# A change to a kernel

A Trainium2 kernel in Tile. Each change is traced through the code before it is run; then its result is given, and at the end why.

## The inputs

From the reference program:

~~~python
D_MODEL = 1024
BATCH = 1
SEQ = 512
DEPTH = 2
N_MIXERS = 2
EPS = 1e-6
NEG_INF = -1e30
HG_HEADS = 8
HG_DK = 128
HG_DV = D_MODEL // HG_HEADS
HG_CHUNK = 64
NSA_HEADS = 16
NSA_KV = 4
NSA_GROUP = NSA_HEADS // NSA_KV
NSA_HD = D_MODEL // NSA_HEADS
CMP_LEN = 32
CMP_STRIDE = 16
SEL_LEN = 64
SEL_TOPK = 16
WINDOW = 512
Q_BLOCK = 32
FORCED_SCORE = 1e4
D_FF = 2816
CONV_W = 3
DEPTH_2 = 1
FFN_RES_WEIGHT = 0.5
CONV_DIM = D_MODEL
CONV_K = 3
GLA_HEADS = 4
GLA_DK = D_MODEL // 2 // GLA_HEADS
GLA_DV = D_MODEL // GLA_HEADS
GLA_QK = GLA_HEADS * GLA_DK
GLA_V = GLA_HEADS * GLA_DV
GATE_RANK = 16
GATE_TAU = 16.0
CHUNK = 64
IN_SIZES = (CONV_DIM, CONV_DIM, CONV_DIM, GLA_QK, GLA_QK, GLA_V, GATE_RANK, GLA_V, D_MODEL, D_MODEL)
IN_COLS = sum(IN_SIZES)
SPLIT_POINTS = tuple(int(s) for s in np.cumsum(IN_SIZES)[:-1])
_drawn_inputs = setup_inputs
def setup_inputs(seed=0):
    out = dict(first_inputs(seed))
    for name, value in second_inputs(seed + 1).items():
        if name != "x":
            out[name + "_2"] = value
    return out
def setup_inputs(seed=0):
    import zlib
    import numpy as np
    out = dict(_drawn_inputs(seed))
    spreads = {}
    factors = {'norm_mix': 4.277,
     'norm_ffn': 4.864,
     'hg_gnorm': 8.0,
     'nsa_cmp_pe': 4.323,
     'ffn_conv_b': 7.454,
     'norm_ffn1_g_2': 5.104,
     'norm_mix_g_2': 2.9,
     'gate_b_2': 4.664,
     'gla_norm_g_2': 96.659,
     'norm_ffn2_g_2': 36.008,
     'final_norm_g_2': 20.286}
    for name, (base, spread) in spreads.items():
        noise = np.random.default_rng([zlib.crc32(name.encode()), seed]).standard_normal(out[name].shape)
        drawn = base * np.exp(spread * noise) if base else spread * noise
        out[name] = __import__('jax').numpy.asarray(drawn.astype(out[name].dtype))
    for name, factor in factors.items():
        out[name] = (out[name] * factor).astype(out[name].dtype)
    return out
~~~

## The kernel

This version passes the check below. Parts that the changes do not touch are left out, as marked.

~~~python
import heapq
from contextlib import ExitStack
import numpy as np
import concourse.bacc as bacc
import concourse.bass as bass
import concourse.tile as tile
from concourse import mybir
from concourse.bass_utils import run_bass_kernel_spmd
from concourse.masks import make_identity
F32 = mybir.dt.float32
F32R = mybir.dt.float32r
I32 = mybir.dt.int32
AF = mybir.ActivationFunctionType
OP = mybir.AluOpType
AX = mybir.AxisListType
# ... lines 16 to 23 left out
RAW_BUFS, HL_BUFS, W2_BUFS = 2, 3, 10
# ... lines 25 to 31 left out
class Weave:
# ... lines 33 to 37 left out
    def spawn(self, gen, delay=0.0):
        task = Task(gen)
        self.n += 1
        heapq.heappush(self.q, (self.t + delay, self.n, task))
        return task
# ... lines 43 to 54 left out
    def pe(self, c):
        self.t += c
        if not self.busy:
            while self.q and self.q[0][0] <= self.t:
                self._run(heapq.heappop(self.q)[2])
    def wait(self, task):
        assert not self.busy
        while not task.done:
            i = next(i for i, e in enumerate(self.q) if e[2] is task)
            self.q[i] = self.q[-1]
            self.q.pop()
            heapq.heapify(self.q)
            if self._run(task):
                i = min((e for e in self.q if e[2] is not task), key=lambda e: (e[0], e[1]))
                self.q.remove(i)
                heapq.heapify(self.q)
                self._run(i[2])
    def wait_in(self, task):
        while not task.done:
            yield None
class Builder:
# ... lines 76 to 78 left out
        self.I = I
        self.out = out
        self.wv = Weave()
# ... lines 82 to 85 left out
    def mark(self, name):
        if MARKS is not None:
            n = self.nc.get_next_instruction_name()
            MARKS.append((int("".join(c for c in str(n) if c.isdigit())), name))
    def t(self, shape, tag, bufs=1, dt=F32):
        self.nm += 1
        return self.sb.tile(shape, dt, name=f"{tag}_{self.nm}", tag=tag, bufs=bufs)
    def big(self, tag, dt=F32):
        return self.t([128, 8, 512], tag, 1, dt)
    def w2(self, dt=F32):
        return self.t([128, 512], "w2", W2_BUFS, dt)
    def pg(self, shape=None):
        self.nm += 1
        return self.ps.tile(shape or [128, 512], F32, name=f"pg_{self.nm}", tag="g", bufs=4)
    def pa(self, i, shape=None):
        self.nm += 1
        return self.ps.tile(shape or [128, 512], F32, name=f"pa{i}_{self.nm}", tag=f"a{i}", bufs=1)
    def w_init(self, blocks):
# ... lines 104 to 108 left out
        self.w_hold = False
        self.w_held = []
# ... lines 111 to 120 left out
    def w_split(self, i, slow=True):
# ... lines 122 to 124 left out
        while i != self.w_split_i:
            yield None
        _, _, nk, _, ncol = self.wb[i]
        raw = self.w_raw.pop(i)
        h = self.t([128, nk, ncol], "wh", HL_BUFS, F32R)
        l = self.t([128, nk, ncol], "wl", HL_BUFS, F32R)
        self.w_hl[i] = (h, l)
        step = max(1, 512 // ncol)
        for k in range(0, nk, step):
            e = min(nk, k + step)
            nc.scalar.activation(h[:, k:e], raw[:, k:e], AF.Copy)
            nc.vector.tensor_tensor(l[:, k:e], raw[:, k:e], h[:, k:e].bitcast(F32), op=OP.subtract)
            if slow:
                yield 1.4
        self.w_split_i += 1
        self.w_dma()
    def w_start(self):
        self.w_dma()
        self.w_dma()
        for i in range(HL_BUFS):
            self.w_task[i] = self.wv.spawn(self.w_split(i))
    def w_get(self, want):
        i = self.w_use_i
        assert self.wb[i][1:] == want[1:] and str(self.wb[i][0]) == str(want[0]), (self.wb[i], want)
        self.w_use_i += 1
        self.wv.wait(self.w_task.pop(i))
        return self.w_hl.pop(i)
    def w_done(self, delay=0.7):
        i = self.w_done_i + HL_BUFS
        self.w_done_i += 1
        if i < len(self.wb):
            if self.w_hold:
# ... lines 157 to 167 stand in the diff
        mm(o, wh, xl, start=False, stop=False)
        mm(o, wl, xh, start=False, stop=last)
    def fm(self, X, jobs, halves=False, kint=False, waits=(), last_delay=0.7):
        xh, xl = X
        got = {}
        parts = HALVES if halves else FULL
        for i, (lo, hi) in enumerate(parts):
            n = hi - lo
            if halves and i < len(waits):
                self.wv.wait(waits[i])
            for jb, (b, ev) in enumerate(jobs):
                if jb not in got:
                    got[jb] = self.w_get(b)
                h, l = got[jb]
                nk, ncol = b[2], b[4]
                mts = [(m, min(128, ncol - m * 128)) for m in range((ncol + 127) // 128)]
                groups = [mts] if kint else [[m] for m in mts]
                for grp in groups:
                    pss = [self.pg() for _ in grp]
                    for k in range(nk):
                        for (m, mw), p in zip(grp, pss):
                            c = slice(m * 128, m * 128 + mw)
                            self.mm3(p[:mw, :n], h[:, k, c], l[:, k, c], xh[:, k, lo:hi], xl[:, k, lo:hi],
                                     k == 0, k == nk - 1)
                            self.wv.pe(3 * n * 0.000424)
                    for (m, mw), p in zip(grp, pss):
                        ev(m, p, lo, hi)
                if i == len(parts) - 1:
                    self.w_done(last_delay if jb == len(jobs) - 1 else 0.7)
    def tm(self, X, jobs, halves=False, waits=()):
# ... lines 198 to 203 left out
        for i, (j, t) in enumerate(order):
            if halves and i % (2 * nj) == 0 and i // (2 * nj) < len(waits):
                self.wv.wait(waits[i // (2 * nj)])
            b, ev = jobs[j]
# ... lines 208 to 211 left out
            p = self.pg()
            for k in range(nk):
                tk = slice(t * 128, t * 128 + 128)
                mm = self.nc.tensor.matmul
                mm(p[:, :n], xh[:, k, tk], h[:, k, :], start=k == 0, stop=False)
                mm(p[:, :n], xh[:, k, tk], l[:, k, :], start=False, stop=False)
                mm(p[:, :n], xl[:, k, tk], h[:, k, :], start=False, stop=k == nk - 1)
                self.wv.pe(3 * n * 0.000424)
            ev(t, p)
            if t == 3:
                self.w_done()
    def split(self, h, l, src, engine="act"):
        if engine == "act":
            self.nc.scalar.activation(h, src, AF.Copy)
        else:
            self.nc.vector.tensor_copy(h, src)
        self.nc.vector.tensor_tensor(l, src, h.bitcast(F32), op=OP.subtract)
    def norm_new(self, double=None):
        self.n_double = double
        self.n_acc = [[self.w2() for _ in range(KT - NPE + 1)] for _ in range(1 if double is None else 2)]
    def norm_add(self, k, lo, hi):
        nc = self.nc
        for i, acc in enumerate(self.n_acc):
            sc = 1.0 if i == 0 else self.n_double[:, k:k + 1]
            x = self.x[:, k, lo:hi]
            if k == 0 or k >= NPE:
                sq = acc[0 if k == 0 else k - NPE + 1]
                nc.scalar.activation(sq[:, lo:hi], x, AF.Square, scale=sc)
            else:
                sq = self.w2()
                nc.scalar.activation(sq[:, lo:hi], x, AF.Square, scale=sc)
                nc.gpsimd.tensor_tensor(acc[0][:, lo:hi], acc[0][:, lo:hi], sq[:, lo:hi], op=OP.add)
    def norm_sum(self, lo, hi, ps, accs):
        mm = self.nc.tensor.matmul
        for j in range(lo // 128, hi // 128):
            c = slice(j * 128, j * 128 + 128)
            for i, acc in enumerate(accs):
                mm(ps[:, c], acc[:, c], self.ones, start=i == 0, stop=i == len(accs) - 1)
                self.wv.pe(0.22)
    def rstd(self, ps, lo, hi):
# ... lines 252 to 254 left out
        sums = ps.rearrange("p (j m) -> p j m", m=128)[:, a:b, 0]
        nc.scalar.activation(r[:, a:b], sums, AF.Sqrt, bias=self.eps, scale=1.0 / D)
        nc.vector.reciprocal(r[:, a:b], r[:, a:b])
        return r
    def bcast(self, ps, r, lo, hi):
        for j in range(lo // 128, hi // 128):
            self.nc.tensor.matmul(ps[:, j * 128:j * 128 + 128], r[:, j:j + 1].to_broadcast([128, 128]),
                                  self.ident, start=True, stop=True)
            self.wv.pe(0.22)
    def norm_outs(self, X, lo, hi, steps):
        nc = self.nc
        pend = None
        for k in range(KT + 1):
# ... lines 268 to 277 left out
            if pend is not None:
                pk, pt, psh = pend
                xl, ph = X[1][:, pk, lo:hi], X[0][:, pk, lo:hi].bitcast(F32)
# ... lines 281 to 286 left out
            if k < KT:
                pend = (k, t1, sh)
    def norm_half(self, X, lo, hi, gs, sh=None, prev=None):
# ... lines 290 to 307 left out
        if prev is not None:
            yield from self.wv.wait_in(prev)
# ... lines 310 to 327 left out
        self.ident = self.t([128, 128], "ident")
# ... lines 329 to 333 left out
    def params(self):
        I, nc = self.I, self.nc
# ... lines 336 to 348 left out
        for gi, g in enumerate(groups):
            n = sum(m for _, m in g)
            st = self.t([128, 128], "pst", 1)
# ... lines 352 to 417 left out
        tiles = []
# ... lines 419 to 444 left out
    def resid(self, first_mt, scale, norm):
        nc = self.nc
        def ev(m, p, lo, hi):
            mt = first_mt + m
            x = self.x[:, mt, lo:hi]
            sc = scale if isinstance(scale, float) else scale[:, mt:mt + 1]
            if scale == 1.0 and isinstance(scale, float):
                nc.vector.tensor_tensor(x, p[:, :hi - lo], x, op=OP.add)
            else:
                nc.vector.scalar_tensor_tensor(x, p[:, :hi - lo], sc, x, op0=OP.mult, op1=OP.add)
            if norm:
                self.norm_add(mt, lo, hi)
        return ev
    def out_proj(self, X, blocks, scale, norm=True, after_half=None, kint_first=True, nhalf=None):
# ... lines 459 to 467 left out
        def ev(m, p, lo, hi):
            base(m, p, lo, hi)
            if m == 1:
                after_half(lo, hi)
        jobs[-1] = (b, ev)
        self.fm(X, jobs, halves=True, last_delay=W_DELAY)
    def norm_to(self, gs, sh=None, double=None, tags=("hTh", "hTl")):
        st = {}
# ... lines 476 to 480 left out
    def next_norm(self, gs, sh=None, tags=("hTh", "hTl")):
        X = self.norm_tiles(tags)
# ... lines 483 to 508 left out
    def hg_core(self, pair, v, o, B, done, gated, gain):
        nc, mm = self.nc, self.nc.tensor.matmul
        par = pair % 2
        st = []
# ... lines 513 to 556 left out
        for a, s in enumerate(st):
# ... lines 558 to 576 left out
            po = self.pa(3)
# ... lines 578 to 610 left out
    def hgrn(self, X, waits):
        nc = self.nc
        w = self.I["hg_w_in"][0]
        blk = lambda c: (w, 0, 8, c, 256)
# ... lines 615 to 617 left out
        def ev_v(i):
            def ev(t, p):
                nc.scalar.activation(v[:, t, i * 256:i * 256 + 256], p[:, :256], AF.Copy)
# ... lines 621 to 625 left out
        def pair_qf(pair, first=False):
            if pair >= 2:
                self.wv.wait(tasks[pair - 2])
            base = (pair % 2) * 6
            def ev_q(m, p, lo, hi):
                nc.scalar.activation(sl(base + m * 3)[:, lo:hi], p[:, :hi - lo], AF.Copy)
# ... lines 632 to 641 left out
            def core():
                if prev is not None:
                    yield from self.wv.wait_in(prev)
# ... lines 645 to 657 left out
        def ev_g(i):
            def ev(m, p, lo, hi):
                h = i * 2 + m
                if h in done:
                    s_ = self.w2()
                    nc.scalar.activation(s_, p, AF.Silu)
                    nc.vector.scalar_tensor_tensor(o[:, h, :], o[:, h, :], gain, s_, op0=OP.mult, op1=OP.mult)
                else:
                    gated.add(h)
                    nc.scalar.activation(o[:, h, :], p, AF.Silu)
# ... lines 668 to 671 left out
        for t in tasks:
            self.wv.wait(t)
# ... lines 674 to 685 left out
    def ffn(self, X, waits, up, down, scale, after, conv=None):
# ... lines 687 to 689 left out
        for r, (a, b) in enumerate(self.ROUNDS):
            self.mark('  up%d' % r)
            mh, ml = self.big("b0", F32R), self.big("b1", F32R)
            for t in range(a, b, 2):
                act = {}
                edge = {}
                def ev_a(m, p, lo, hi):
# ... lines 697 to 703 left out
                    if conv is None:
# ... lines 705 to 708 left out
                    nc.scalar.activation(c[:, lo:hi], p[:, :n], AF.Identity, scale=w(2), bias=cb[:, f:f + 1])
                    for j, d in ((1, 1), (0, 2)):
                        nc.vector.scalar_tensor_tensor(c[:, lo + d:hi], p[:, :n - d], w(j), c[:, lo + d:hi],
                                                       op0=OP.mult, op1=OP.add)
                    if lo:
                        e = edge[m]
                        nc.vector.scalar_tensor_tensor(c[:, lo:lo + 2], e, w(0), c[:, lo:lo + 2],
                                                       op0=OP.mult, op1=OP.add)
                        nc.vector.scalar_tensor_tensor(c[:, lo:lo + 1], e[:, 1:2], w(1), c[:, lo:lo + 1],
                                                       op0=OP.mult, op1=OP.add)
                    elif hi < S:
# ... lines 720 to 722 left out
                def ev_v(m, p, lo, hi):
# ... lines 724 to 726 left out
                    self.split(mh[:, f, lo:hi], ml[:, f, lo:hi], s_[:, lo:hi])
                first = r == 0 and t == a
                self.fm(X, [((up, 0, 8, t * 128, 256), ev_a), ((up, 0, 8, DFF + t * 128, 256), ev_v)],
# ... lines 730 to 732 left out
            self.mark('  dn%d' % r)
            self.out_proj((mh, ml), [(down, a, b - a, i * 256, 256) for i in range(4)], scale,
                          norm=r == len(self.ROUNDS) - 1, after_half=after)
    NSA_COLS = (1792, 2304, 2560, 1024, 1280, 1536, 2048, 0, 256, 512, 768)
    def nsa_tables(self):
        nc = self.nc
        self.E = self.w2()
        nc.gpsimd.iota(self.E, pattern=[[-1, 512]], base=384, channel_multiplier=1,
                       allow_small_or_imprecise_dtypes=True)
        nc.gpsimd.affine_select(self.E, self.E, pattern=[[-1, 512]], compare_op=OP.is_ge, fill=1e33,
                                base=384, channel_multiplier=1)
        self.Ec = self.t([128, 4, 32], "Ec")
        nc.gpsimd.iota(self.Ec, pattern=[[128, 4], [-16, 32]], base=0, channel_multiplier=1,
                       allow_small_or_imprecise_dtypes=True)
        nc.vector.tensor_scalar(self.Ec, self.Ec, -15.5, None, op0=OP.add)
        nc.gpsimd.affine_select(self.Ec, self.Ec, pattern=[[128, 4], [-16, 32]], compare_op=OP.is_ge,
                                fill=1e33, base=-31, channel_multiplier=1)
        self.hm = self.t([128, 4], "hm")
        nc.vector.memset(self.hm, 0.0)
        for i in range(4):
            nc.vector.memset(self.hm[i * 32:i * 32 + 32, i:i + 1], 1.0)
# ... lines 754 to 757 left out
        self.zero = self.t([128, 1], "zero")
        nc.vector.memset(self.zero, 0.0)
        I = self.I
        self.cw1, self.cw2, self.cpe = [], [], []
        small = self.w2()
        for c in range(2):
            w1 = [self.w2().rearrange("p (l o) -> p l o", o=64) for _ in range(2)]
# ... lines 765 to 769 left out
            w2 = small[:64, c * 128:c * 128 + 64]
            nc.scalar.dma_start(w2, I["nsa_cmp_w2"][0, c])
            pe = small[:32, c * 128 + 64:c * 128 + 128]
            nc.scalar.dma_start(pe, I["nsa_cmp_pe"][0, c])
            pp = self.pa(c)
            nc.tensor.transpose(pp[:64, :32], pe, self.ident[:32, :32])
            pt = self.t([128, 32], f"cpe_{c}")
            nc.vector.tensor_copy(pt[0:64], pp[:64, :32])
            nc.scalar.activation(pt[64:128], pp[:64, :32], AF.Copy)
            self.cw1.append(w1)
            self.cw2.append(w2)
            self.cpe.append(pt)
    def nsa_compress(self, U, kcp, vcr):
        nc, mm = self.nc, self.nc.tensor.matmul
        for c in range(2):
            p = self.pa(0)
            for l in range(16):
                rhs = U[:, c].rearrange("p g (n l) -> p l g n", l=16)[:, l]
                mm(p[:64, :128], self.cw1[c][l // 8][:, l % 8, :], rhs, start=l == 0, stop=l == 15)
                self.wv.pe(0.22)
                if l % 4 == 3:
                    yield 0.1
            if c == 0:
                hid = self.w2()[:64, :128]
                nc.scalar.activation(hid, p[:64, :128], AF.Silu)
            else:
                hid = self.w2()
                nc.scalar.activation(hid[:64].rearrange("p (g i n) -> p g i n", g=4, i=4),
                                     p[:64, :128].rearrange("p (g n) -> p g n", g=4)[:, :, None, :]
                                     .to_broadcast([64, 4, 4, 32]), AF.Silu)
            yield 1.0
            p2 = self.pa(1)
            if c == 0:
# ... lines 803 to 809 stand in the diff
                    self.wv.pe(0.43)
                pv = p2[:, :256].rearrange("p (g d) -> p g d", g=4)
                nc.scalar.activation(vcr[:, :, 0:64], pv, AF.Copy)
                nc.vector.tensor_tensor(vcr[:, :, 64:128], pv, vcr[:, :, 0:64].bitcast(F32), op=OP.subtract)
    def nsa(self, X, waits):
        nc, mm, wv = self.nc, self.nc.tensor.matmul, self.wv
        w = self.I["nsa_w_in"][0]
        blk = lambda c: (w, 0, 8, c, 48 if c == 2560 else 256)
        slope = [2.0 ** (-8.0 * (h + 1) / 16) for h in range(16)]
        V = self.t([128, 2, 4, 4, 128], "b0", 1, F32R)
        K = self.t([128, 2, 4, 512], "b1", 1, F32R)
# ... lines 821 to 827 stand in the diff
                pv = p[:, :256].rearrange("p (g d) -> p g d", g=4)
                nc.scalar.activation(V[:, br, t, :, 0:64], pv, AF.Copy)
                nc.vector.tensor_tensor(V[:, br, t, :, 64:128], pv, V[:, br, t, :, 0:64].bitcast(F32),
                                        op=OP.subtract)
            return ev
        def ev_gate(m, p, lo, hi):
            gf = self.w2()
            nc.scalar.activation(gf[:48], p[:48], AF.Sigmoid)
            pt = self.pa(0)
            for t in range(4):
                nc.tensor.transpose(pt[:, t * 48:t * 48 + 48], gf[:48, t * 128:t * 128 + 128], self.ident[:48, :48])
                wv.pe(0.11)
            nc.vector.tensor_copy(gt.rearrange("p t c -> p (t c)"), pt[:, :192])
            g0 = gt[:, 0].rearrange("p (h c) -> p h c", c=3)[:, :, 0]
            nc.vector.tensor_scalar(g0, g0, self.tm0, None, op0=OP.mult)
        def ev_c(c):
            def ev(m, p, lo, hi):
                pv = p.rearrange("p (n l) -> p n l", l=16)
                for e in range(2):
                    r = slice(e * 64, e * 64 + 64)
                    g = m * 2 + e
                    uv = U[:, c, g].rearrange("p (n l) -> p n l", l=16)
                    pe = self.cpe[c][r]
                    nc.vector.tensor_tensor(uv[0:64], pv[r], pe[:, None, 0:16].to_broadcast([64, 32, 16]), op=OP.add)
                    nc.vector.tensor_tensor(uv[64:128, 0:31], pv[r, 1:32],
                                            pe[:, None, 16:32].to_broadcast([64, 31, 16]), op=OP.add)
            return ev
        def ev_k(br):
            def ev(m, p, lo, hi):
                e0, e1 = m * 2, m * 2 + 1
                tmp = self.w2(F32R)
                nc.scalar.activation(K[0:64, br, e0], p[0:64], AF.Copy)
                nc.vector.tensor_tensor(K[64:128, br, e0], p[0:64], K[0:64, br, e0].bitcast(F32), op=OP.subtract)
                nc.scalar.activation(tmp[64:128], p[64:128], AF.Copy)
# ... lines 862 to 871 stand in the diff
        self.fm(X, [(blk(1024), ev_c(0))])
        self.fm(X, [(blk(1280), ev_c(1))])
# ... lines 874 to 967 stand in the diff
                np_ = max(n, 256)
                if t == 0:
                    p01 = self.pg()
                    p = p01[:, 0:256]
                elif t == 1:
                    p = p01[:, 256:512]
                else:
                    p = self.pg()
                tk = slice(t * 128, t * 128 + 128)
# ... lines 977 to 999 stand in the diff
                for j in range(t + 1):
                    nc.tensor.transpose(pA[:, j, t * 128:t * 128 + 128], pa[t][:, j * 128:j * 128 + 128], self.ident)
# ... lines 1002 to 1008 stand in the diff
                pB = self.pa(1 + jj, [128, 2, 256])
                for j in (jj * 2, jj * 2 + 1):
                    for t in range(2 if j < 3 else 1):
                        tt = 2 + t if j < 3 else 3
                        nc.tensor.transpose(pB[:, j % 2, (tt - 2) * 128:(tt - 2) * 128 + 128],
                                            pa[tt][:, j * 128:j * 128 + 128], self.ident)
                        wv.pe(0.11)
                if jj == 0:
                    nc.scalar.activation(h_[:, 0:2], pB, AF.Copy)
                    nc.vector.tensor_tensor(l_[:, 0:2], pB, h_[:, 0:2].bitcast(F32), op=OP.subtract)
                else:
                    for (j, c) in ((2, slice(0, 256)), (3, slice(128, 256))):
# ... lines 1021 to 1026 stand in the diff
            if br == 0:
                po[h] = self.pa(3) if h % 2 == 0 else self.pg()
            p = po[h]
            for X_, lo, nj in ((PTA[b], 0, 2), (PTB[b], 256, 4)):
                for j in range(nj):
                    vv = V[:, br, j, g, :]
                    for i in range(2):
                        mm(p[:, lo:lo + 256], vv, X_[i][:, j, :], start=br == 0 and lo == 0 and j == 0 and i == 0,
                           stop=False)
                    wv.pe(0.22)
            if br == 1:
                ph, pl = cmpP[g]
                vv = cmpV[g][:, h % 4, :]
                mm(p, vv, ph, start=False, stop=False)
                mm(p, vv, pl, start=False, stop=True)
                wv.pe(0.43)
                r = slice((h % 2) * 64, (h % 2) * 64 + 64)
                tmp = self.w2()
# ... lines 1045 to 1073 stand in the diff
            self.split(oh[:, k, :], ol[:, k, :], Q[:, k, :])
        return oh, ol
    HY = dict(cb=0, cc=1024, cu=2048, q=3072, k=3584, v=4096, lr=5120, r=5136, ga=6160, gb=7184)
    def hy_blocks(self):
        I = self.I
        w = I["w_in_2"][0]
        sec = lambda n, c=256: (w, 0, 8, n, c)
        H = self.HY
        out = [sec(H["v"] + i * 256) for i in range(4)]
        out += [sec(H["lr"], 16)]
        for i in range(2):
            out += [sec(H["q"] + i * 256), sec(H["k"] + i * 256)]
        out += [sec(H["r"] + i * 256) for i in range(4)]
        for i in range(4):
            out += [sec(H["cc"] + i * 256), sec(H["cu"] + i * 256), sec(H["cb"] + i * 256)]
        self.wc = [(I["w_out_conv_2"][0], 0, 8, i * 256, 256) for i in range(4)]
# ... lines 1090 to 1095 left out
    def gla_consts(self):
        nc = self.nc
        self.gcont = self.t([128, 1024], "hmask")
        f = self.w2()[:, :128]
# ... lines 1100 to 1104 left out
        for i in range(2):
# ... lines 1106 to 1110 left out
            self.gm.append(m[:, None, :].to_broadcast([128, 4, 128]))
        self.one = self.t([128, 1], "one")
        nc.vector.memset(self.one, 1.0)
        self.rmask = self.w2()
        nc.vector.memset(self.rmask, 1.0)
        nc.vector.memset(self.rmask.rearrange("p (c t) -> p c t", t=64)[:, :, 0:1], 0.0)
        self.gwu = self.w2()
        nc.scalar.dma_start(self.gwu[:16], self.I["gate_w_up_2"][0])
    def gla_core(self, h, q, k, glr, v, o):
        nc, mm, wv = self.nc, self.nc.tensor.matmul, self.wv
        c8 = lambda ap: ap.rearrange("p (c t) -> p c t", t=64)
        c4 = lambda ap: ap.rearrange("p (c t) -> p c t", t=128)
        p = self.pa(0)
        mm(p, self.gwu[:16, h * 128:h * 128 + 128], glr[:16], start=True, stop=True)
        wv.pe(0.86)
        z, e = self.w2(), self.w2()
        nc.scalar.activation(z, p, AF.Identity, bias=self.P("gate_b_2", h, 1))
        nc.scalar.activation(e, z, AF.Abs)
        nc.scalar.activation(e, e, AF.Exp, scale=-1.0)
        nc.scalar.activation(e, e, AF.Ln, bias=self.one)
        nc.vector.tensor_scalar(z, z, 0.0, 1.0 / 16, op0=OP.min, op1=OP.mult)
        nc.vector.scalar_tensor_tensor(z, e, -1.0 / 16, z, op0=OP.mult, op1=OP.add)
        yield 3.0
        b = e
        nc.vector.tensor_tensor_scan(b, self.rmask, z, 0.0, op0=OP.mult, op1=OP.add)
        E1, E2 = z, self.w2()
        nc.vector.tensor_tensor(c8(E2), c8(b), c8(b)[:, :, 31:32].to_broadcast([128, 8, 64]), op=OP.subtract)
        nc.scalar.activation(E1, E2, AF.Exp)
        nc.scalar.activation(E2, E2, AF.Exp, scale=-1.0)
        nc.vector.tensor_tensor(E1, q, E1, op=OP.mult)
        nc.vector.tensor_tensor(E2, k, E2, op=OP.mult)
        yield 2.0
        eb = self.w2()
        nc.scalar.activation(eb, b, AF.Exp)
        bl = self.t([128, 8], "bl", 2)
        nc.vector.tensor_copy(bl, c8(b)[:, :, 63])
        nc.vector.tensor_tensor(c8(b), bl[:, :, None].to_broadcast([128, 8, 64]), c8(b), op=OP.subtract)
        nc.scalar.activation(b, b, AF.Exp)
# ... lines 1149 to 1152 left out
        yield 2.0
        sc = eb
        nc.gpsimd.memset(sc, 0.0)
        for i, (ks, qs) in enumerate(((E2, E1), (k, q))):
            p = self.pa(i, [128, 4, 128])
            for c in range(4):
                cc = slice(c * 128, c * 128 + 128)
                mm(p[:, c, :], ks[:, cc], qs[:, cc], start=True, stop=True)
# ... lines 1161 to 1167 left out
        nc.vector.tensor_tensor(kp[:, :, 0], kp[:, :, 0], dp[:, :, 1:2].to_broadcast([128, 4, 64]), op=OP.mult)
        nc.vector.tensor_tensor(qp[:, :, 1], qp[:, :, 1], dp[:, :, 0:1].to_broadcast([128, 4, 64]), op=OP.mult)
        yield 2.5
        pt = self.pa(0)
# ... lines 1172 to 1192 left out
        for dv in range(2):
            po = self.pa(2 + dv)
# ... lines 1195 to 1222 left out
    def hybrid(self, X, waits, after):
        nc, mm, wv = self.nc, self.nc.tensor.matmul, self.wv
        H = self.HY
        w = self.I["w_in_2"][0]
        blk = lambda c, n=256: (w, 0, 8, c, n)
        v = self.t([128, 4, 1024], "b0")
        o = self.big("b1")
        qk = self.big("b2")
        R = self.big("b3")
        def ev_v(i):
            def ev(t, p):
                nc.scalar.activation(v[:, t, i * 256:i * 256 + 256], p[:, :256], AF.Copy)
            return ev
        self.tm(X, [(blk(H["v"] + i * 256), ev_v(i)) for i in range(2)], halves=True, waits=waits)
# ... lines 1237 to 1242 left out
        def ev_cp(slot, sc):
            def ev(m, p, lo, hi):
                nc.scalar.activation(qk[:, slot + m, :], p, AF.Copy, scale=sc)
# ... lines 1246 to 1253 left out
        core = wv.spawn(cores(), 1.0)
        def ev_r(i):
            def ev(m, p, lo, hi):
                nc.scalar.activation(R[:, i * 2 + m, :], p, AF.Silu)
# ... lines 1258 to 1260 left out
        wv.wait(core)
# ... lines 1262 to 1318 left out
    def final_half(self, lo, hi, ot):
# ... lines 1320 to 1330 left out
        for j in range(lo // 128, hi // 128):
            for i in range(2):
# ... lines 1333 to 1336 left out
                nc.scalar.activation(ot[:, j, i * 512:i * 512 + 512], p.rearrange("p k t -> p (k t)"), AF.Copy,
                                     scale=r[:, j:j + 1])
# ... lines 1339 to 1341 left out
        I = self.I
# ... lines 1343 to 1360 left out
        I = self.I
# ... lines 1362 to 1389 left out
    def build(self, stop=99):
        nc, wv = self.nc, self.wv
# ... lines 1392 to 1402 left out
        X, after, tasks = self.next_norm(self.gs("norm_mix", 0, 1), self.m(0, 0))
        for lo, hi in HALVES:
# ... lines 1405 to 1408 left out
        begin, st = self.norm_to(self.gs("norm_ffn", 0, 4), self.m(0, 3), tags=("b2", "b3"))
# ... lines 1410 to 1417 left out
        def begin1():
            wv.wait(t1)
# ... lines 1420 to 1426 left out
        begin, st = self.norm_to(self.gs("norm_ffn", 1, 4), self.m(1, 3))
# ... lines 1428 to 1430 left out
        I = self.I
# ... lines 1432 to 1439 left out
        if stop == 4:
            for t in self.st2["tasks"]:
                wv.wait(t)
            return self.dump()
        begin, st = self.norm_to(self.P("norm_mix_g_2"))
# ... lines 1445 to 1462 left out
        for t in tasks:
            wv.wait(t)
def build(tc, I, out, stop=99):
# ... lines 1466 to 1470 left out
    I = {}
    feed = {}
    for n, a in arrays.items():
        I[n] = nc.dram_tensor(f"in_{n}_dram", a.shape, mybir.dt.from_np(a.dtype), kind="ExternalInput").ap()
# ... lines 1475 to 1480 left out
~~~

## The check

Each version is built for the chip and then run in the instruction-level simulator with its race detector on. The run must end, and the outputs must be finite and agree with the reference within bounds. A version can fail by a data race, a semaphore race, a deadlock, NaN or inf, wrong values, a read of memory that it has not written, or a refusal by the build. The simulator fills memory that was never written with NaN and refuses most reads of bytes that still belong to an earlier tile. Tile gives a tile its slot at its first write; tiles of one tag take their slots in the order in which the code first writes them, while other ready work may be reordered; a deadlock over slots is found when the kernel is built.

## Change 1, to the kernel above

~~~diff
--- before.py
+++ after.py
@@ -157,11 +157,11 @@
                 self.w_held.append(i)
             else:
                 self.w_task[i] = self.wv.spawn(self.w_split(i), delay)
-    def w_release(self):
-        self.w_hold = False
-        for i in self.w_held:
+    def w_release(self, n=None):
+        self.w_hold = n is not None
+        for i in self.w_held[:n]:
             self.w_task[i] = self.wv.spawn(self.w_split(i), 0.7)
-        self.w_held = []
+        self.w_held = self.w_held[n:] if n else []
     def mm3(self, o, wh, wl, xh, xl, first, last):
         mm = self.nc.tensor.matmul
         mm(o, wh, xh, start=first, stop=False)
@@ -803,7 +803,7 @@
                 mm(p2[:64, :128], self.cw2[0], hid, start=True, stop=True)
                 self.wv.pe(0.22)
                 nc.scalar.activation(kcp[0:64], p2[:64, :128], AF.Copy)
-                nc.vector.tensor_tensor(kcp[64:128], p2[:64, :128], kcp[0:64].bitcast(F32), op=OP.subtract)
+                nc.scalar.activation(kcp[64:128], p2[:64, :128], AF.Copy)
             else:
                 for g in range(4):
                     mm(p2[:, g * 64:g * 64 + 64], hid[:64, g * 128:g * 128 + 128], self.cw2[1], start=True, stop=True)
@@ -821,7 +821,7 @@
         Q = self.big("b2")
         U = self.t([128, 2, 4, 512], "b3")
         gt = self.t([128, 4, 48], "gt")
-        kcp = self.t([128, 128], "kcp", 1, F32R)
+        kcp = self.t([128, 128], "kcp")
         vcr = self.t([128, 4, 128], "w2", W2_BUFS, F32R)
         def ev_v(br):
             def ev(t, p):
@@ -862,10 +862,6 @@
                 nc.vector.tensor_tensor(K[64:128, br, e1], p[64:128], tmp[64:128].bitcast(F32), op=OP.subtract)
                 nc.vector.tensor_copy(K[0:64, br, e1], tmp[64:128])
             return ev
-        def ev_q(i):
-            def ev(m, p, lo, hi):
-                nc.scalar.activation(Q[:, i * 2 + m, :], p, AF.Copy, scale=-0.125)
-            return ev
         nc.gpsimd.memset(U[64:128, :, :, 496:512], 0.0)
         self.tm(X, [(blk(1792), ev_v(0)), (blk(2304), ev_v(1))], halves=True, waits=waits)
         self.fm(X, [(blk(2560), ev_gate)])
@@ -874,94 +870,75 @@
         comp = wv.spawn(self.nsa_compress(U, kcp, vcr), 1.5)
         self.fm(X, [(blk(1536), ev_k(0))])
         self.fm(X, [(blk(2048), ev_k(1))])
-        for i in range(4):
-            self.w_hold = i == 3
-            self.fm(X, [(blk(i * 256), ev_q(i))])
-        wv.wait(comp)
-        scr = [self.t([128, 2048], tag, HL_BUFS) for tag in ("wh", "wl")]
-        self.mark('nsa-att')
-        ring = [self.big("hTh", F32R), self.big("hTl", F32R)]
-        slot = lambda i: ring[i // 8][:, i % 8, :]
-        PTA = [[slot(12 + b * 2 + i).rearrange("p (j t) -> p j t", j=2) for i in range(2)] for b in range(2)]
-        b3 = self.big("b3", F32R)
-        PTB = [[b3[:, (b * 2 + i) * 2:(b * 2 + i) * 2 + 2, :].rearrange("p a (j t) -> p (a j) t", j=2)
-                for i in range(2)] for b in range(2)]
-        for b in range(2):
-            for i in range(2):
-                nc.gpsimd.memset(PTA[b][i][:, 1, 0:128].bitcast(F32), 0.0)
-                nc.gpsimd.memset(PTB[b][i][:, 3, 0:128].bitcast(F32), 0.0)
-        qA, qB = {}, {}
+        cmpT = {}
+        def cmp_probs(g):
+            bias = self.w2()
+            bv = bias.rearrange("p (t h n) -> p t h n", t=4, h=4)
+            for i in range(4):
+                nc.gpsimd.tensor_scalar(bv[:, :, i], self.Ec, slope[g * 4 + i], 0.0, op0=OP.mult, op1=OP.add)
+            z = self.w2()
+            z3 = z.rearrange("p (a n) -> p a n", n=32)
+            zv = z.rearrange("p (t h n) -> p t h n", t=4, h=4)
+            for e in range(2):
+                p = self.pa(e)
+                r = slice(e * 64, e * 64 + 64)
+                pv_ = p[:, :256].rearrange("p (t h n) -> p t h n", t=4, h=2)
+                for t in range(4):
+                    for i in range(2):
+                        mm(pv_[:, t, i], Q[r, g * 2 + i, t * 128:t * 128 + 128], kcp[r, g * 32:g * 32 + 32],
+                           start=True, stop=True)
+                        wv.pe(0.06)
+                nc.vector.tensor_tensor(zv[:, :, e::2], pv_, bv[:, :, e::2], op=OP.add)
+            mn = self.t([128, 16], "cst", 4)
+            nc.vector.tensor_reduce(mn, z3, AX.X, OP.min)
+            yield 1.0
+            nc.vector.tensor_tensor(z3, z3, mn[:, :, None].to_broadcast([128, 16, 32]), op=OP.subtract)
+            nc.scalar.activation(z, z, AF.Exp, scale=-1.0)
+            yield 1.5
+            se = self.t([128, 16], "cst", 4)
+            nc.vector.tensor_reduce(se, z3, AX.X, OP.add)
+            nc.vector.reciprocal(se, se)
+            gv = gt.rearrange("p t (h c) -> p t h c", c=3)[:, :, g * 4:g * 4 + 4, 0]
+            sv = se.rearrange("p (t h) -> p t h", t=4)
+            nc.vector.tensor_tensor(sv, sv, gv, op=OP.mult)
+            yield 0.5
+            nc.vector.tensor_tensor(z3, z3, se[:, :, None].to_broadcast([128, 16, 32]), op=OP.mult)
+            yield 1.0
+            p = self.pa(1)
+            for t in range(4):
+                nc.tensor.transpose(p[:, t * 128:t * 128 + 128], z[:, t * 128:t * 128 + 128], self.ident)
+                wv.pe(0.11)
+            cmpT[g] = self.w2()
+            nc.scalar.activation(cmpT[g], p, AF.Copy)
+        qA, qB, qslots = {}, {}, []
         def pack(h):
-            i = h % 6
-            A, B_ = slot(i * 2), slot(i * 2 + 1)
+            A, B_ = qslots[h % 6]
             r = slice((h % 2) * 64, (h % 2) * 64 + 64)
             o = slice(64 - (h % 2) * 64, 128 - (h % 2) * 64)
             src = Q[r, h // 2, :]
             nc.scalar.activation(A[r], src, AF.Copy)
-            nc.vector.tensor_copy(A[o], A[r])
+            nc.gpsimd.tensor_copy(A[o], A[r])
             nc.vector.tensor_tensor(B_[r], src, A[r].bitcast(F32), op=OP.subtract)
-            nc.vector.tensor_copy(B_[o], B_[r])
+            nc.gpsimd.tensor_copy(B_[o], B_[r])
             qA[h], qB[h] = A, B_
-        cmpP, cmpV = {}, {}
-        def cmp_scores(g):
-            st = scr[1][:, 1280:1792]
-            for i in range(4):
-                h = g * 4 + i
-                p = self.pg()
-                kc = kcp[:, g * 32:g * 32 + 32]
-                mm(p[:32], kc, qA[h], start=True, stop=False)
-                mm(p[:32], kc, qB[h], start=False, stop=True)
-                wv.pe(0.43)
-                nc.scalar.activation(st[i * 32:i * 32 + 32], p[:32], AF.Copy)
-            return st
-        def cmp_soft(g, st):
-            p = self.pg()
-            for t in range(4):
-                nc.tensor.transpose(p[:, t * 128:t * 128 + 128], st[:, t * 128:t * 128 + 128], self.ident)
-                wv.pe(0.11)
-            z = scr[0][:, 1280:1792]
-            zv = z.rearrange("p (t h n) -> p t h n", t=4, h=4)
-            pv = p.rearrange("p (t h n) -> p t h n", t=4, h=4)
-            for i in range(4):
-                nc.vector.scalar_tensor_tensor(zv[:, :, i], self.Ec, slope[g * 4 + i], pv[:, :, i],
-                                               op0=OP.mult, op1=OP.add)
-            z3 = z.rearrange("p (a n) -> p a n", n=32)
-            mn = self.t([128, 16], "cst", 4)
-            nc.vector.tensor_reduce(mn, z3, AX.X, OP.min)
-            nc.vector.tensor_tensor(z3, z3, mn[:, :, None].to_broadcast([128, 16, 32]), op=OP.subtract)
-            nc.scalar.activation(z, z, AF.Exp, scale=-1.0)
-            se = self.t([128, 16], "cst", 4)
-            nc.vector.tensor_reduce(se, z3, AX.X, OP.add)
-            nc.vector.reciprocal(se, se)
-            gv = gt.rearrange("p t (h c) -> p t h c", c=3)[:, :, g * 4:g * 4 + 4, 0]
-            nc.vector.tensor_tensor(se.rearrange("p (t h) -> p t h", t=4), se.rearrange("p (t h) -> p t h", t=4),
-                                    gv, op=OP.mult)
-            nc.vector.tensor_tensor(z3, z3, se[:, :, None].to_broadcast([128, 16, 32]), op=OP.mult)
-            return z
-        def cmp_fin(g, z):
-            p = self.pg()
-            for t in range(4):
-                nc.tensor.transpose(p[:, t * 128:t * 128 + 128], z[:, t * 128:t * 128 + 128], self.ident)
-                wv.pe(0.11)
-            ph, pl = self.w2(F32R), self.w2(F32R)
-            self.split(ph, pl, p)
-            vp = self.t([128, 4, 128], "w2", W2_BUFS, F32R)
-            nc.vector.tensor_tensor(vp, vcr[:, g, None, :].to_broadcast([128, 4, 128]).bitcast(F32),
-                                    self.hm[:, :, None].to_broadcast([128, 4, 128]), op=OP.mult)
-            cmpP[g], cmpV[g] = (ph, pl), vp
         NTc = self.t([128, 2, 512], "hmask")
+        def bias_of(h):
+            nc.gpsimd.tensor_scalar(NTc[:, h % 2, :], self.E, slope[h], 0.0, op0=OP.mult, op1=OP.add)
+        def packs():
+            for h in range(4):
+                pack(h)
+                if h < 2:
+                    bias_of(h)
+                yield 1.5
         units = [(h, br) for h in range(16) for br in range(2)]
-        NT, P_, po = {}, {}, {}
+        n_units = len(units)
+        scr, P_, stat, po = [], {}, {}, {}
         def qk(u):
             h, br = units[u]
             g = h // 4
-            if br == 0:
-                NT[h] = NTc[:, h % 2, :]
-                nc.gpsimd.tensor_scalar(NT[h], self.E, slope[h], 0.0, op0=OP.mult, op1=OP.add)
             mn = self.t([128, 4], "mn", 3)
             se = self.t([128, 4], "se", 3)
-            f = self.t([128, 4], "pf", 3)
-            pa = []
+            zs = scr[u % 3]
             p01 = None
             for t in range(4):
                 n = t * 128 + 128
@@ -977,23 +954,23 @@
                 mm(p[:, :np_], qA[h][:, tk], K[:, br, g, :np_], start=True, stop=False)
                 mm(p[:, :np_], qB[h][:, tk], K[:, br, g, :np_], start=False, stop=True)
                 wv.pe(np_ * 0.00085)
-                z = scr[u % 2][:, (0, 128, 384, 768)[t]:(128, 384, 768, 1280)[t]]
-                nc.vector.tensor_tensor_reduce(z[:, :n], p[:, :n], NT[h][:, 384 - 128 * t:512], 1.0, 3e38,
+                z = zs[t]
+                nc.vector.tensor_tensor_reduce(z, p[:, :n], NTc[:, h % 2, 384 - 128 * t:512], 1.0, 3e38,
                                                op0=OP.add, op1=OP.min, accum_out=mn[:, t:t + 1])
-                nc.scalar.activation(z[:, :n], z[:, :n], AF.Exp, scale=-1.0, bias=mn[:, t:t + 1],
-                                     accum_out=se[:, t:t + 1])
-                pa.append(z)
-            gv = gt[:, :, h * 3 + 1 + br]
-            for a in (0, 2):
-                nc.vector.reciprocal(f[:, a:a + 2], se[:, a:a + 2])
-                nc.vector.tensor_tensor(f[:, a:a + 2], f[:, a:a + 2], gv[:, a:a + 2], op=OP.mult)
+                nc.scalar.activation(z, z, AF.Exp, scale=-1.0, bias=mn[:, t:t + 1], accum_out=se[:, t:t + 1])
+            stat[u] = se
+        def scale(u):
+            h, br = units[u]
+            se = stat.pop(u)
+            f = self.t([128, 4], "pf", 3)
+            nc.vector.reciprocal(f, se)
+            nc.vector.tensor_tensor(f, f, gt[:, :, h * 3 + 1 + br], op=OP.mult)
             for t in range(4):
-                n = t * 128 + 128
-                nc.gpsimd.tensor_scalar(pa[t][:, :n], pa[t][:, :n], f[:, t:t + 1], self.zero,
-                                        op0=OP.mult, op1=OP.add)
-            P_[u] = pa
+                z = scr[u % 3][t]
+                nc.gpsimd.tensor_scalar(z, z, f[:, t:t + 1], self.zero, op0=OP.mult, op1=OP.add)
+        PTA, PTB = [], []
         def tr(u):
-            pa = P_.pop(u)
+            pa = scr[u % 3]
             b = u % 2
             pA = self.pa(0, [128, 2, 256])
             for t in range(2):
@@ -1002,7 +979,7 @@
                     wv.pe(0.11)
             h_, l_ = PTA[b]
             for (j, c) in ((0, slice(0, 256)), (1, slice(128, 256))):
-                nc.vector.tensor_copy(h_[:, j, c], pA[:, j, c])
+                nc.scalar.activation(h_[:, j, c], pA[:, j, c], AF.Copy)
                 nc.vector.tensor_tensor(l_[:, j, c], pA[:, j, c], h_[:, j, c].bitcast(F32), op=OP.subtract)
             h_, l_ = PTB[b]
             for jj in range(2):
@@ -1021,6 +998,14 @@
                         nc.scalar.activation(h_[:, j, c], pB[:, j - 2, c], AF.Copy)
                         nc.vector.tensor_tensor(l_[:, j, c], pB[:, j - 2, c], h_[:, j, c].bitcast(F32),
                                                 op=OP.subtract)
+        cmpP, cmpV = {}, {}
+        def cmp_split(g):
+            ph, pl = self.w2(F32R), self.w2(F32R)
+            self.split(ph, pl, cmpT.pop(g))
+            vp = self.t([128, 4, 128], "w2", W2_BUFS, F32R)
+            nc.gpsimd.tensor_tensor(vp, vcr[:, g, None, :].to_broadcast([128, 4, 128]).bitcast(F32),
+                                    self.hm[:, :, None].to_broadcast([128, 4, 128]), op=OP.mult)
+            cmpP[g], cmpV[g] = (ph, pl), vp
         def pv(u):
             h, br = units[u]
             g, b = h // 4, u % 2
@@ -1045,29 +1030,67 @@
                 nc.scalar.activation(tmp[64:128], p[0:64], AF.Copy)
                 nc.vector.tensor_tensor(Q[r, h // 2, :], tmp[64:128], p[64:128], op=OP.add)
                 del po[h]
-        for h in range(4):
-            pack(h)
-        st = cmp_scores(0)
-        z = cmp_soft(0, st)
-        qk(0)
-        cmp_fin(0, z)
-        n = len(units)
-        pend = {}
-        for u in range(n):
+        def ev_q(i):
+            def ev(m, p, lo, hi):
+                nc.scalar.activation(Q[:, i * 2 + m, :], p, AF.Copy, scale=-0.125)
+                if i == 3 and m == 0:
+                    qk(0)
+            return ev
+        side = []
+        for i in range(4):
+            self.w_hold = i >= 2
+            if i == 3:
+                for task in side:
+                    wv.wait(task)
+                for tag in ("wh", "wl"):
+                    scr.append(self.t([128, 2048], tag, HL_BUFS))
+                cuts = ((0, 128), (128, 384), (384, 768), (768, 1280))
+                a, b = scr
+                scr[:] = [[a[:, x:y] for x, y in cuts], [b[:, x:y] for x, y in cuts],
+                          [a[:, 1280 + x:1280 + y] for x, y in cuts[:3]] + [b[:, 1280:1792]]]
+            self.fm(X, [(blk(i * 256), ev_q(i))])
+            if i == 1:
+                wv.wait(comp)
+                b3 = self.big("b3", F32R)
+                qslots += [(b3[:, j * 2, :], b3[:, j * 2 + 1, :]) for j in range(4)]
+                side.append(wv.spawn(packs(), 0.5))
+                side.append(wv.spawn(cmp_probs(0), 0.5))
+                side.append(wv.spawn(cmp_probs(1), 4.0))
+            elif i > 1:
+                side.append(wv.spawn(cmp_probs(i), 0.5))
+        self.w_release(1)
+        self.mark('nsa-att')
+        ra, rb = self.big("hTh", F32R), self.big("hTl", F32R)
+        for b in range(2):
+            PTB.append([ra[:, (b * 2 + i) * 2:(b * 2 + i) * 2 + 2, :].rearrange("p a (j t) -> p (a j) t", j=2)
+                        for i in range(2)])
+            PTA.append([rb[:, b * 2 + i, :].rearrange("p (j t) -> p j t", j=2) for i in range(2)])
+            for i in range(2):
+                nc.gpsimd.memset(PTA[b][i][:, 1, 0:128].bitcast(F32), 0.0)
+                nc.gpsimd.memset(PTB[b][i][:, 3, 0:128].bitcast(F32), 0.0)
+        qslots += [(rb[:, 4 + j * 2, :], rb[:, 5 + j * 2, :]) for j in range(2)]
+        scale(0)
+        qk(1)
+        tr(0)
+        scale(1)
+        qk(2)
+        wv.wait(side[-1])
+        cmp_split(0)
+        for u in range(n_units):
             h, br = units[u]
-            g = h // 4
-            if u + 1 < n:
-                qk(u + 1)
-            tr(u)
-            if h + 4 < 16 and br == 1:
+            if u + 2 < n_units:
+                scale(u + 2)
+            if u + 3 < n_units:
+                if br == 0 and h + 2 < 16:
+                    bias_of(h + 2)
+                qk(u + 3)
+            pv(u)
+            if h % 4 == 0 and br == 0 and h:
+                cmp_split(h // 4)
+            if u + 1 < n_units:
+                tr(u + 1)
+            if br == 0 and h + 4 < 16:
                 pack(h + 4)
-            if u >= 1:
-                pv(u - 1)
-            if g < 3 and h % 4 == 3 and br == 1:
-                pend["z"] = cmp_soft(g + 1, cmp_scores(g + 1))
-            if g > 0 and h % 4 == 0 and br == 0:
-                cmp_fin(g, pend.pop("z"))
-        pv(n - 1)
         self.w_release()
         oh, ol = self.big("hTh", F32R), self.big("hTl", F32R)
         for k in range(KT):
~~~

### Trace

1. The hunks, in order.
- `w_release(n=None)`: may release only the first n held weight splits and keep `w_hold` set.
- `nsa_compress`: `kcp[64:128]` becomes a ScalarE copy of the same PSUM rows instead of a residue.
- `kcp`: becomes F32, shape unchanged.
- Old `ev_q` is removed. The new one calls `qk(0)` at block 3, m == 0.
- `cmp_probs(g)` (tags w2, cst, PSUM a0 and a1) replaces `cmp_scores`, `cmp_soft` and `cmp_fin`; `cmp_split` makes the F32R pieces.
- `pack`: slots come from `qslots` (four heads in b3, two in hTl), with shifted copies on GpSimd.
- `qk` is cut in two, `qk` and `scale`; `scr` has three sets carved from one wh and one wl tile.
- `tr`: two copies move from VectorE to ScalarE.
- PTB moves to hTh, PTA to hTl; the attention pipeline is deeper.

2. Weight slots (wh and wl, `HL_BUFS` 3). `NSA_COLS` puts the Q blocks at 7, 8, 9, 10. `w_done` of 7 spawns split 10, and of 8 spawns split 11. With `self.w_hold = i >= 2`, those of 9 and 10 append 12 and 13. While block 10 multiplies, wh holds 10, 11 and the `scr` tile, which takes the slot freed by 8 or 9: three of three. Does any order of first writes cycle? If 11 writes after `scr`, two slots are still free for the pair. After block 10, `w_release(1)` spawns 12, which takes 10's slot. `b` in wl is first written in `qk(1)`; 12's low tile and `b` share the two slots free by then, in either order. The final `w_release()` has n None, so `held[:None]` spawns 13 and `w_held` becomes []. No `w_get` happens in between. Closed.

3. `scr` carving. The cuts give widths 128, 256, 384, 512, equal to n. Set 2 uses `a[1280:2048]` for three pieces and `b[1280:1792]` for the fourth; both fit 2048 and overlap nothing. A block tile has 8 × 256 = 2048 words, so the slot size is unchanged.

4. `qk(0)` inside block 3's eviction. It reads `qA[0]`, `qB[0]`, K and `NTc[:, 0]`. `packs()` was spawned at i == 1 and waited by `for task in side: wv.wait(task)` at i == 3, before `fm`. `pack(0)` to `pack(3)` read `Q[:, 0]` and `Q[:, 1]`, written by block 0. `scr` is filled before `fm`. It takes three g banks of four, and the evicted p has already been read by the Q copy. Closed by the wait on `side`.

5. b3 lifetime. U lies in b3 and is read by `nsa_compress`. `wv.wait(comp)` precedes `b3 = self.big("b3", F32R)`, so U's readers are all in code before b3's first write. hTh and hTl are first rewritten after the fourth `fm`, the last reader of X. b3 holds 4 × 2 slices, rb holds PTA in 0..3 and q slots in 4..7, ra holds PTB in 0..7. No overlap.

6. `cmp_probs` indices. Head `2*(g*2+i)+e` is `g*4 + 2i + e`, and `zv[:, :, e::2]` picks e and e + 2: they agree. Group g needs Q slices 2g and 2g+1, block g; g 0 and 1 are spawned after block 1, 2 after 2, 3 after 3. kcp rows 64:128 now repeat rows 0:64, matching Q rows of the odd head. Both operands are F32, contraction 64, output 32 columns. The former stack paired hi and lo key parts with split q; plain fp32 gives the same product. The bias is slope × Ec, added as before, then min, subtract, exp, sum, gate: the same arithmetic.

7. PSUM in `cmp_probs`. e = 0 uses rows 0..63 into bank a0, e = 1 rows 64..127 into a1. The Trainium skill's PSUM page states that different row tiles may not write one bank at the same time; here they have separate banks. Each matmul has start and stop, so clearing bits over the bank loses nothing that accumulates.

8. Could `cmp_probs(3)` open a0 in the middle of `tr(0)`'s a0? It is due 0.5 after spawn. `qk(1)` adds 0.218, 0.218, 0.326, so its first segment runs inside `qk(1)`, which uses only g banks. The next segment, about 1.0 later, has no PSUM; the last one with `pa(1)` comes after 1.5 + 0.5 + 1.0 more. From about 0.76 these land near 1.8, 3.3, 3.8 and 4.8, while `qk(1)`, `tr(0)` (ten transposes, 1.1) and `qk(2)` end near 3.5. The transposes therefore run in `wv.wait(side[-1])`. Closed.

9. w2 slots (10). After comp: E and vcr. Tasks 0 and 1 together add bias, z and cmpT each: 2 + 6 = 8. Task 3: 2 + 3 cmpT + bias + z + cmpT = 8. `cmp_split(0)`: 2 + 4 + 3 = 9, falling to 8 once cmpT 0 is read, plus a `tmp` in `pv`: 9. `cmp_split(1)` follows `pv(8)`, when group 0's three tiles had their last reader in `pv(7)`. cst has two tasks × 2 = 4 of 4. No cycle.

10. Loop by hand. Before it: scale 0, qk 1, tr 0, scale 1, qk 2. u = 0: scale 2, `bias_of(2)` overwrites NTc slot 0 after qk 0 and 1; qk 3 writes set 0, read by tr 0; pv 0; tr 1; `pack(4)` into rb. u = 4: `pack(6)` overwrites slot 0, head 0, last read by qk 1. u = 5: qk 8 uses head 4, packed at u = 0. u = 8: qk 11, pv 8, `cmp_split(1)`, tr 9. u = 29: scale 31, pv 29, tr 30. u = 31: pv 31 only. tr(u+1) writes parity (u+1)%2, last read by pv(u−1). The se and mn tiles stay within 3.

11. Q overwriting. `pv` at br = 1 writes head h's Q rows. `pack(h+4)` and `cmp_probs(3)` read other heads, or finish before the loop through `wv.wait(side[-1])`.

12. New operand forms. `nc.gpsimd.tensor_copy(A[o], A[r])` shifts by 64 partitions on SBUF; A[r] comes from ScalarE, and B_[r] from VectorE, so the consecutive-Pool hazard is not between these two copies. The Trainium skill does not say that a shifted start is refused there. `vp` in F32R on GpSimd multiplies already rounded values by 0 or 1, so it is exact. `cmp_split` and bias operands are SBUF; GpSimd meets no PSUM.

13. Weighing. No cycle, stale byte or wrong index was found. The riskiest new access is `qk(0)` within block 3's eviction, writing wh while block 10 is live; `self.w_hold = i >= 2` with the wait on `side` closes it. A remaining risk is the GpSimd shifted F32R copy. The forecast is a pass.

Verdict before the run: it passes the check (chance of passing: 80 in 100).

### Result

The version passed the check.

## Why change 1 passed

A near version failed with a data race:

~~~text
PsumBankConflict: PSUM bank conflict (core 0): PE WRITE(pa0_925_7283) and the earlier PE WRITE(pa0_925_7283) both use PSUM bank 4, partitions 0-31, and nothing orders them: the earlier instruction is PE instruction #4276 and engine PE is only synchronized with PE instructions through #4200. PSUM collision: two Tensor Engine matmuls from different row tiles (stationary operands at SBUF partitions 0 and 64, tiling mode 64x128) write the same PSUM bank quadrant (partitions 0-127 and 0-127) without ordering. The PE array runs different row tiles of one tiling mode concurrently; on trn2 this is NRT error 1004 (PSUM_COLLISION) at 4 or more fp32 columns per matmul and silently wrong sums at 1-2 col [cut]
~~~

From that version to this one:

~~~diff
--- before.py
+++ after.py
@@ -877,16 +877,17 @@
             for i in range(4):
                 nc.gpsimd.tensor_scalar(bv[:, :, i], self.Ec, slope[g * 4 + i], 0.0, op0=OP.mult, op1=OP.add)
-            p = self.pa(0)
-            for t in range(4):
-                for i in range(4):
-                    h = g * 4 + i
-                    r = slice((h % 2) * 64, (h % 2) * 64 + 64)
-                    c = t * 128 + i * 32
-                    mm(p[:, c:c + 32], Q[r, h // 2, t * 128:t * 128 + 128], kcp[r, g * 32:g * 32 + 32],
-                       start=True, stop=True)
-                    wv.pe(0.06)
             z = self.w2()
             z3 = z.rearrange("p (a n) -> p a n", n=32)
-            nc.vector.tensor_tensor(z, p, bias, op=OP.add)
+            zv = z.rearrange("p (t h n) -> p t h n", t=4, h=4)
+            for e in range(2):
+                p = self.pa(e)
+                r = slice(e * 64, e * 64 + 64)
+                pv_ = p[:, :256].rearrange("p (t h n) -> p t h n", t=4, h=2)
+                for t in range(4):
+                    for i in range(2):
+                        mm(pv_[:, t, i], Q[r, g * 2 + i, t * 128:t * 128 + 128], kcp[r, g * 32:g * 32 + 32],
+                           start=True, stop=True)
+                        wv.pe(0.06)
+                nc.vector.tensor_tensor(zv[:, :, e::2], pv_, bv[:, :, e::2], op=OP.add)
             mn = self.t([128, 16], "cst", 4)
             nc.vector.tensor_reduce(mn, z3, AX.X, OP.min)
~~~

The place most likely to break is the score loop in `cmp_probs`. Its contraction is 64 rows: `r = slice(e * 64, e * 64 + 64)` puts even heads on the row tile at partition 0 and odd heads on the one at 64. The Trainium skill's PSUM page says that different row tiles may not access one bank at the same time and that software must order them. The line that keeps this is `p = self.pa(e)`: each row tile has its own PSUM tile and tag, a0 or a1. Eight matmuls of 32 columns fill `p[:, :256]`, and `zv[:, :, e::2]` puts each half back in head order.

The near version had one `p = self.pa(0)` for all sixteen matmuls, with `r = slice((h % 2) * 64, (h % 2) * 64 + 64)` alternating from head to head. Its message names that pattern: two PE writes of `pa0_925_7283` in bank 4, stationary operands at partitions 0 and 64, tiling mode 64x128. The bank rule is stated by both the message and the skill page. At 32 columns the message's case is error 1004, not the silent sums.

The second bank also serves the later `p = self.pa(1)` for the transposes. That is a new tile of the tag, first written after the e = 1 tile is released.

The trace in hindsight. Step 7 decided it: it named the row-tile rule and closed it by the two banks, which is what separates this version from the near one. Step 13 instead ranked `qk(0)` inside block 3's eviction as riskiest; step 4 had closed that by the wait on `side`.

No step that bears on the result is false, but these two details are. Step 1 says that PTA moves to hTl; the old `slot(12 + b * 2 + i)` already lay in `ring[1]`, which is hTl, so PTA only moves from slices 4..7 to 0..3. Step 8's clock leaves out the sixteen `wv.pe(0.06)` of the first segment, 0.96 in all, so `qk(2)` ends near 4.5 and not 3.5; the transposes still come due after that, so its order stands. Recounted: ten transposes in `tr(0)` are 3 + 4 + 3; `qk(1)` is 1.197; w2 stays within its 10; set 2 ends at 1280 + 768 = 2048.

Steps 2 and 9 lean on left-out lines, `w_dma` and any unseen w2 user. The pass settles for the simulator step 12's doubt about the shifted GpSimd F32R copy, and that the tight wh, wl and w2 slots build without a cycle. What the chip does with that copy is not run.

To carry over. When matmuls with 64-row contractions replace full ones, check the start partition of each stationary operand against the PSUM bank it writes: row tiles at 0 and 64 of one tiling mode must not write the same PSUM bank quadrant without an order between their writes; separate banks avoid this.
